# A change to a kernel

A Trainium2 kernel in Tile. Each change is traced through the code before it is run; then its result is given, and at the end why.

## The inputs

From the reference program:

~~~python
D_MODEL = 2048
BATCH = 1
SEQ = 256
DEPTH = 2
N_A_LAYERS = DEPTH // 2
N_B_LAYERS = DEPTH - N_A_LAYERS
SSM_GROUP = 16
SSM_GROUPS = D_MODEL // SSM_GROUP
SSM_STATE = 64
SCAN_CHUNK = 128
HEAD_DIM = 128
N_HEADS = D_MODEL // HEAD_DIM
DILATION_CFG = ((128, 1), (512, 4), (2048, 16))
N_GROUPS = len(DILATION_CFG)
ATTN_BLOCK = 128
D_FF = -(-8 * D_MODEL // (3 * 256)) * 256
EPS = 1e-6
RET_HEADS = 6
RET_W = RET_HEADS * HEAD_DIM
RET_CHUNK = 128
DIFF_HEADS = 4
DIFF_QK = HEAD_DIM // 2
DIFF_W = DIFF_HEADS * HEAD_DIM
Q_BLOCK = 128
LRU_W = 768
LRU_BLOCKS = 8
LRU_BW = LRU_W // LRU_BLOCKS
CONV_W = 4
LRU_C = 8.0
D_MIX = RET_W + DIFF_W + LRU_W
SPLIT_SIZES = (RET_W, RET_W, RET_W, RET_W,
               DIFF_W, DIFF_W, DIFF_W, DIFF_W,
               LRU_W, LRU_W)
D_IN = sum(SPLIT_SIZES)
ROPE_THETA = 10000.0
_drawn_inputs = setup_inputs
def setup_inputs(seed=0):
    out = dict(first_inputs(seed))
    for name, value in second_inputs(seed + 1).items():
        if name != "x":
            out[name + "_2"] = value
    return out
def setup_inputs(seed=0):
    import zlib
    import numpy as np
    out = dict(_drawn_inputs(seed))
    spreads = {}
    factors = {'mix_norm': 2.716,
     'ssm_a_re': 200.0,
     'kv_norm': 3.837,
     'k_norm': 8.0,
     'q_norm': 8.0,
     'diff_lambda_k1_2': 3.469,
     'diff_subln_g_2': 15.852,
     'lru_ba_2': 200.0,
     'lru_bx_2': 64.0,
     'lru_conv_b_2': 8.0,
     'lru_wa_2': 2.698,
     'post_norm_g_2': 3.33}
    for name, (base, spread) in spreads.items():
        noise = np.random.default_rng([zlib.crc32(name.encode()), seed]).standard_normal(out[name].shape)
        drawn = base * np.exp(spread * noise) if base else spread * noise
        out[name] = jnp.asarray(drawn.astype(out[name].dtype))
    for name, factor in factors.items():
        out[name] = (out[name] * factor).astype(out[name].dtype)
    return out
~~~

## The kernel

This version passes the check below. Parts that the changes do not touch are left out, as marked.

~~~python
import math
from contextlib import ExitStack
import concourse.bass as bass
import concourse.tile as tile
from concourse import mybir
from concourse._compat import with_exitstack
from concourse.masks import make_identity
F32 = mybir.dt.float32
F32R = mybir.dt.float32r
BF16 = mybir.dt.bfloat16
I32 = mybir.dt.int32
AF = mybir.ActivationFunctionType
ALU = mybir.AluOpType
AX = mybir.AxisListType
PSUM = bass.MemoryType.PSUM
EPS = 1e-6
D = 2048
KT = D // 128
WB = (2, 4)
VD, WD = 1, 1
class Ctx:
    pass
def load_unit(k, W, r0, nk, c0, cw):
    nc = k.nc
    raw = k.wraw.tile([128, 4, 512], F32, name="wraw")
# ... lines 26 to 30 left out
    for a in range(0, nk, 2):
        n = min(2, nk - a)
        hi = k.whi.tile([128, 2, 512], F32R, name="whi")
        lo = k.wlo.tile([128, 2, 512], F32R, name="wlo")
        nc.scalar.copy(hi[:, :n, :cw], raw[:, a:a + n, :cw])
        nc.vector.tensor_tensor(
            lo[:, :n, :cw], raw[:, a:a + n, :cw], hi[:, :n, :cw].bitcast(F32), ALU.subtract
        )
        for j in range(n):
            parts.append((hi[:, j, :cw], lo[:, j, :cw]))
    return parts
def gemm(k, xT, groups, W, c0, cw, ps=None):
    nc = k.nc
    xh, xl = xT
    if ps is None:
        ps = [k.psg.tile([128, 512], F32, name="psg") for _ in range(2)]
# ... lines 47 to 60 left out
def kgroups(n=KT, row0=0, kt0=0):
    return [[(kt0 + j, row0 + j * 128) for j in range(i, min(i + 4, n))] for i in range(0, n, 4)]
def split_transposed(k, src, dst, kts, gain=None):
    nc = k.nc
    hi, lo = dst
    for i0 in range(0, len(kts), 2):
        pt = k.psm.tile([128, 2, 256], F32, name="psm")
        pair = kts[i0:i0 + 2]
        for i, kt in enumerate(pair):
            for t in range(2):
                nc.tensor.transpose(pt[:, i, t * 128:(t + 1) * 128], src(t, i0 + i), k.ident)
        n = len(pair)
        if gain is None:
            h, l = hi[:, pair[0]:pair[0] + n, :], lo[:, pair[0]:pair[0] + n, :]
            nc.scalar.copy(h, pt[:, :n, :])
            nc.vector.tensor_tensor(l, pt[:, :n, :], h.bitcast(F32), ALU.subtract)
        else:
            for i, kt in enumerate(pair):
                gcol = gain[:, kt:kt + 1]
                nc.scalar.activation(hi[:, kt, :], pt[:, i, :], AF.Copy, scale=gcol)
                nc.vector.scalar_tensor_tensor(
                    lo[:, kt, :], pt[:, i, :], gcol, hi[:, kt, :].bitcast(F32), ALU.mult, ALU.subtract
                )
def act_pair(k, slot):
    p = k.act[slot]
    return (p.tile([128, KT, 256], F32R, name=f"act{slot}_hi"), p.tile([128, KT, 256], F32R, name=f"act{slot}_lo"))
def load_gain(k, vec):
    g = k.small.tile([128, KT], F32, name="gain")
    k.nc.scalar.dma_start(g, vec.rearrange("(k p) -> p k", p=128))
    return g
def rstd_of(k, ss, n, cols):
    nc = k.nc
    r = k.small.tile([128, 16], F32, name="rstd")
    nc.scalar.activation(r[:, :cols], ss, AF.Sqrt, scale=1.0 / n, bias=k.eps)
    nc.vector.reciprocal(r[:, :cols], r[:, :cols])
    return r
def x_stats(k):
    nc = k.nc
    ss = k.small.tile([128, 2], F32, name="ss")
    for t in range(2):
        part = k.small.tile([128, 4], F32, name="sspart")
        for n in range(4):
            junk = k.small.tile([128, 512], BF16, name="junk")
            nc.scalar.activation(junk, k.x[:, t, n * 512:(n + 1) * 512], AF.Square, accum_out=part[:, n:n + 1])
        nc.vector.tensor_reduce(ss[:, t:t + 1], part, AX.X, ALU.add)
    return rstd_of(k, ss, D, 2)
def x_transposed(k, gain, slot):
    xT = act_pair(k, slot)
    split_transposed(k, lambda t, kt: k.x[:, t, kt * 128:(kt + 1) * 128], xT, list(range(KT)), gain)
    return xT
@with_exitstack
def ffn(ctx, k, layer):
    nc, I = k.nc, k.I
    work = ctx.enter_context(k.tc.tile_pool(name="ffnw", bufs=2))
# ... lines 115 to 120 left out
    for s0 in range(0, nch, 4):
        n = min(4, nch - s0)
        mid = act_pair(k, 0)
        for c in range(s0, s0 + n):
            pg = gemm(k, xT, kgroups(), wgu, c * 512, 512)
            sil = []
            for t in range(2):
                s = work.tile([128, 512], F32, name="sil")
                nc.scalar.activation(s, pg[t], AF.Silu, scale=rstd[:, t:t + 1])
                sil.append(s)
            pu = gemm(k, xT, kgroups(), wgu, dff + c * 512, 512)
            m = work.tile([128, 2, 512], F32, name="midt")
# ... lines 133 to 135 left out
        for nn in range(4):
            pd = gemm(k, mid, kgroups(4 * n, s0 * 512), wd, nn * 512, 512)
            for t in range(2):
                xs = k.x[:, t, nn * 512:(nn + 1) * 512]
                nc.vector.tensor_tensor(xs, xs, pd[t], ALU.add)
def exp_col(k, pool, x):
    nc = k.nc
    n = pool.tile([128, 1], F32, name="ec_n")
    p = pool.tile([128, 1], F32, name="ec_p")
    ni = pool.tile([128, 1], I32, name="ec_i")
    nc.vector.tensor_scalar(x, x, 88.0, -87.0, ALU.min, ALU.max)
    nc.vector.tensor_scalar(n, x, math.log2(math.e), MAGIC, ALU.mult, ALU.add)
    nc.vector.tensor_scalar(n, n, -MAGIC, None, ALU.add)
    for c in (0.693359375, -2.12194440e-4):
        nc.vector.scalar_tensor_tensor(x, n, -c, x, ALU.mult, ALU.add)
    nc.vector.memset(p, 1.0 / math.factorial(8))
    for m in range(7, -1, -1):
        nc.vector.tensor_scalar(p, p, x, 1.0 / math.factorial(m), ALU.mult, ALU.add)
    nc.vector.tensor_scalar(n, n, 127.0, 8388608.0, ALU.add, ALU.mult)
    nc.vector.tensor_copy(ni, n)
    nc.vector.tensor_tensor(p, p, ni.bitcast(F32), ALU.mult)
    return p
def s5(k):
    nc, tc, I = k.nc, k.tc, k.I
    top = ExitStack()
    sA = top.enter_context(tc.tile_pool(name="s5a", bufs=1, side="right"))
    low = ExitStack()
    sB = low.enter_context(tc.tile_pool(name="s5b", bufs=1, side="right"))
    dr = top.enter_context(tc.tile_pool(name="s5d", bufs=1, space=bass.MemoryType.DRAM))
    ident = k.ident
    def cmul(out, t, a, b, c, d, sign, eng=None):
        e = eng or nc.vector
        e.tensor_tensor(out, a, b, ALU.mult)
        e.tensor_tensor(t, c, d, ALU.mult)
        e.tensor_tensor(out, out, t, ALU.add if sign > 0 else ALU.subtract)
    ar, ai = (sB.tile([128, 64], F32, name=n) for n in ("ar", "ai"))
    dt = sB.tile([128, 1], F32, name="dt")
    gain = sB.tile([128, 16], F32, name="s5gain")
    dsk = sB.tile([128, 16], F32, name="s5d")
    braw = k.x[:, 0, :].rearrange("p (r q h) -> p r q h", r=2, h=16)
    craw = k.x[:, 1, :].rearrange("p (r h q) -> p r h q", r=2, h=16)
    xs = sA.tile([64, 4, D], F32, name="S")
    xr = I["x"][0].rearrange("(c j) f -> c j f", j=4)
    nc.sync.dma_start(dt, I["ssm_log_dt"][0].rearrange("(g o) -> g o", o=1))
    nc.sync.dma_start(ai, I["ssm_a_im"][0])
    nc.sync.dma_start(ar, I["ssm_a_re"][0])
    nc.sync.dma_start(gain, I["mix_norm"][0].rearrange("(g h) -> g h", h=16))
    for j in range(4):
        nc.sync.dma_start(xs[:, j, :], xr[:, j, :])
    for r, n in enumerate(("re", "im")):
        nc.sync.dma_start(braw[:, r], I["ssm_b_" + n][0])
    nc.sync.dma_start(dsk, I["ssm_d"][0].rearrange("(g h) -> g h", h=16))
    for r, n in enumerate(("re", "im")):
        nc.sync.dma_start(craw[:, r], I["ssm_c_" + n][0])
    for r in range(2):
        nc.gpsimd.tensor_tensor(
            braw[:, r], braw[:, r], gain.unsqueeze(1).to_broadcast([128, 64, 16]), ALU.mult
        )
    pad = sA.tile([128, 2, 64, 2, 64], F32, name="pad")
    nc.gpsimd.memset(pad[64:128, 0], 0.0)
    nc.gpsimd.memset(pad[0:64, 1], 0.0)
    dtv = exp_col(k, sB, dt)
    lr, th, sn, cs, em, nr, den, w0, tq, ang, cre = (
        sB.tile([128, 64], F32, name="p_" + n)
        for n in ("lr", "th", "sn", "cs", "em", "nr", "den", "w0", "tq", "ang", "cre")
    )
    mag, cim = th, ang
    nc.vector.tensor_scalar(ang, ai, dtv, None, ALU.mult)
    reduce_angle(k, sB, ang, 64, wide=False)
    nc.vector.tensor_scalar(w0, ang, 0.5, None, ALU.mult)
    sincos(k, sB, ang, 64, sn, cs)
    nc.scalar.activation(w0, w0, AF.Sin)
    nc.vector.tensor_scalar(lr, ar, -1e-4, None, ALU.min)
    nc.vector.tensor_scalar(th, lr, dtv, 0.5, ALU.mult, ALU.mult)
    nc.scalar.activation(th, th, AF.Tanh)
    nc.vector.tensor_scalar(em, th, -1.0, 1.0, ALU.mult, ALU.add)
    nc.vector.reciprocal(em, em)
    nc.vector.scalar_tensor_tensor(em, th, 2.0, em, ALU.mult, ALU.mult)
    pw = sB.tile([128, 4, 2, 64], F32, name="pw")
    nc.vector.tensor_scalar(mag, em, 1.0, None, ALU.add)
    nc.vector.tensor_tensor(pw[:, 3, 0], mag, cs, ALU.mult)
    nc.vector.tensor_tensor(pw[:, 3, 1], mag, sn, ALU.mult)
    t2 = sB.tile([128, 2, 64], F32, name="t2")
    for o, a, e in ((2, 3, 1), (0, 2, 2)):
        ar_, ai_ = pw[:, a:a + e, 0], pw[:, a:a + e, 1]
        br_, bi_ = (pw[:, a, r].unsqueeze(1).to_broadcast([128, e, 64]) for r in range(2))
        cmul(pw[:, o:o + e, 0], t2[:, :e], ar_, br_, ai_, bi_, -1)
        cmul(pw[:, o:o + e, 1], t2[:, :e], ar_, bi_, ai_, br_, 1)
    nc.vector.scalar_tensor_tensor(w0, w0, -2.0, w0, ALU.mult, ALU.mult)
    nc.vector.tensor_tensor(nr, em, cs, ALU.mult)
    nc.vector.tensor_tensor(nr, nr, w0, ALU.add)
    ni = pw[:, 3, 1]
    cmul(den, tq, lr, lr, ai, ai, 1)
    nc.vector.reciprocal(den, den)
    cmul(cre, tq, nr, lr, ni, ai, 1)
    cmul(cim, tq, ni, lr, nr, ai, -1)
    nc.vector.tensor_tensor(cre, cre, den, ALU.mult)
    nc.vector.tensor_tensor(cim, cim, den, ALU.mult)
    pc = sB.tile([128, 2, 4, 64], F32, name="pc")
    t4 = sB.tile([128, 4, 64], F32, name="t4")
    def b1(a):
        return a.unsqueeze(1).to_broadcast([128, 4, 64])
    cmul(pc[:, 0], t4, pw[:, :, 0], b1(cre), pw[:, :, 1], b1(cim), -1)
    cmul(pc[:, 1], t4, pw[:, :, 0], b1(cim), pw[:, :, 1], b1(cre), 1)
    ss = sA.tile([64, 4], F32, name="ss")
    xn = sA.tile([64, 64, 2, 4, 16], F32, name="M")
    flat = xn.rearrange("p a b c d -> p (a b c d)")
    for j in range(4):
        nc.scalar.activation(flat[:, j * D:(j + 1) * D], xs[:, j, :], AF.Square, accum_out=ss[:, j:j + 1])
    rs = sA.tile([64, 4], F32, name="rs")
    nc.scalar.activation(rs, ss, AF.Sqrt, scale=1.0 / D, bias=k.eps[:64])
    nc.vector.reciprocal(rs, rs)
    for j in range(4):
        o, i = xn[:, :, :, j, :], xs[:, j, :].rearrange("p (a g h) -> p g a h", a=2, h=16)
        if j < 2:
            nc.scalar.activation(o, i, AF.Copy, scale=rs[:, j:j + 1])
        else:
            nc.vector.tensor_scalar(o, i, rs[:, j:j + 1], None, ALU.mult)
    def scatter(pt, dst, dve):
        for gh in range(2):
            for half in range(2):
                o, i = dst(slice(64 * gh, 64 * gh + 64), gh, half), pt[64 * half:64 * half + 64, :, 64 * gh:64 * gh + 64]
                if 2 * gh + half < dve:
                    nc.vector.tensor_copy(o, i)
                else:
                    nc.scalar.copy(o, i)
    def turn(src, dst, dve=0):
        pt = k.psm.tile([128, 4, 128], F32, name="psm")
        for i in range(4):
            nc.tensor.transpose(pt[:, i, :], src(i), ident)
        scatter(pt, dst, dve)
    def into_pad(ri, a):
        return lambda rows, gh, half: pad[rows, gh, :, ri, a + half:a + 8:2].rearrange("p g i -> p i g")
    U = sA.tile([128, 64, 64], F32, name="U")
    for g0 in range(0, 64, 8):
        pt = k.psm.tile([128, 8, 64], F32, name="psm")
        for i in range(8):
            nc.tensor.transpose(pt[:, i, :], xn[:, g0 + i].rearrange("p a c d -> p (a c d)"), ident[:64, :64])
        nc.scalar.copy(U[:, g0:g0 + 8, :], pt)
    A1 = sA.tile([128, 2, 64], F32, name="A1")
    A2 = sA.tile([128, 2, 64], F32, name="A2")
    pt = k.psm.tile([128, 128], F32, name="psm")
    nc.tensor.transpose(pt, pw[:, 0].rearrange("p r q -> p (r q)"), ident)
    for gh in range(2):
        rows = slice(64 * gh, 64 * gh + 64)
        for r in range(2):
            nc.scalar.copy(A1[rows, r], pt[0:64, rows])
            nc.scalar.activation(A2[rows, r], pt[64:128, rows], AF.Copy, scale=1.0 if r else -1.0)
    vpool = sB.tile([128, 2, 16, 64], F32, name="bb")
    for ri in range(2):
        for p0 in range(0, 64, 16):
            if p0 == 48:
                eng = nc.gpsimd
                vb = vpool[:, ri].rearrange("p a (j h) -> p a j h", j=4)
                t0 = sB.tile([128, 16, 4, 16], F32, name="s5tp")
            else:
                eng = nc.vector
                vb = sB.tile([128, 16, 4, 16], F32, name="vb", bufs=2)
                t0 = sB.tile([128, 16, 4, 16], F32, name="s5t", bufs=2)
            def b4(r):
                return braw[:, r, p0:p0 + 16, :].unsqueeze(2).to_broadcast([128, 16, 4, 16])
            def l4(r):
                return pc[:, r, :, p0:p0 + 16].rearrange("p j q -> p q j").unsqueeze(3).to_broadcast([128, 16, 4, 16])
            if ri == 0:
                cmul(vb, t0, b4(0), l4(0), b4(1), l4(1), -1, eng)
            else:
                cmul(vb, t0, b4(0), l4(1), b4(1), l4(0), 1, eng)
            vf = vb.rearrange("p (a q) j h -> p a (q j h)", q=2)
            for i0 in (0, 4):
                turn(lambda i: vf[:, i0 + i, :], into_pad(ri, p0 + 2 * i0), VD)
    S = sA.tile([128, 64, 2, 64], F32, name="S")
    nc.gpsimd.memset(S[:, 0], 0.0)
    for ri in range(2):
        for g0 in range(0, 64, 16):
            ps = [k.psg.tile([128, 8, 64], F32, name="psg") for _ in range(2)]
            for gh in range(2):
                for i in range(16):
                    nc.tensor.matmul(
                        ps[i // 8][64 * gh:64 * gh + 64, i % 8, :], pad[:, gh, g0 + i, ri, :], U[:, g0 + i, :],
                        start=True, stop=True,
                    )
            for i in range(2):
                g = g0 + 8 * i
                nc.scalar.copy(S[:, 1:64, ri, g:g + 8], ps[i][:, :, 0:63].rearrange("p g c -> p c g"))
    def bch(a):
        return a.unsqueeze(1).to_broadcast([128, 16, 64])
    wst = sA.tile([128, 8, 16, 64], F32, name="M")
    nc.scalar.mul(craw[:, 1], craw[:, 1], -1.0)
    for ri in range(2):
        for l in range(4):
            if l == 0:
                wb = craw[:, ri]
            else:
                wb = wst[:, 2 * (l - 1) + ri]
                t0 = sB.tile([128, 16, 64], F32, name="s5t", bufs=2)
                cr, ci = bch(pw[:, 4 - l, 0]), bch(pw[:, 4 - l, 1])
                if ri == 0:
                    cmul(wb, t0, craw[:, 0], cr, craw[:, 1], ci, 1)
                else:
                    cmul(wb, t0, craw[:, 1], cr, craw[:, 0], ci, -1)
            wf = wb.rearrange("p (a b) q -> p a (b q)", b=2)
            for i0 in (0, 4):
                turn(lambda i: wf[:, i0 + i, :], into_pad(ri, l * 16 + 2 * i0), WD)
    bb = sB.tile([128, 2, 16, 64], F32, name="bb")
    bv = braw.rearrange("p r q h -> p r h q")
    bT = wst[:, 6:8].rearrange("p r h q -> p (r h q)").rearrange("p (r h q) -> p r h q", r=2, h=16)
    for ri in range(2):
        t0 = sB.tile([128, 16, 64], F32, name="s5tp")
        cmul(bb[:, ri], t0, bv[:, 0], bch(cim if ri else cre), bv[:, 1], bch(cre if ri else cim), 1 if ri else -1, nc.gpsimd)
        bf = bb[:, ri].rearrange("p (a b) q -> p a (b q)", b=2)
        for i0 in (0, 4):
            turn(
# ... lines 348 to 350 left out
    dT = sA.tile([128, 2, 2, 8], F32, name="dT")
    eye = sA.tile([128, 16], F32, name="eye")
    nc.vector.tensor_tensor(dsk, dsk, gain, ALU.mult)
    pt = k.psm.tile([16, 128], F32, name="psm")
    nc.tensor.transpose(pt, dsk, ident)
    nc.gpsimd.memset(dT, 0.0)
    nc.gpsimd.memset(eye, 0.0)
    pv = pt.rearrange("p (a b q i) -> p a b q i", a=2, b=2, q=4)
    for q in range(4):
        r = slice(32 * q, 32 * q + 16)
        nc.scalar.copy(dT[r], pv[:, :, :, q, :])
        nc.gpsimd.tensor_copy(eye[r], ident[r, r])
    low.close()
    k.act = [k.ctx.enter_context(tc.tile_pool(name="acta", bufs=1))]
    load_x(k)
    M = sA.tile([128, 2, 64, 64], F32, name="M")
    nc.gpsimd.memset(M[:, 0], 0.0)
    zb = sA.tile([128, 512], BF16, name="zb")
    nc.gpsimd.memset(zb, 0.0)
    def bank(ps, start):
        nc.tensor.matmul(ps.rearrange("p a b -> p (a b)"), zb[:, 0:128], zb, start=start, stop=not start)
    for half in range(2):
        for gh in range(2):
            ps = k.psm.tile([128, 8, 64], F32, name="psm")
            bank(ps, True)
            for i in range(8):
                for r in range(2):
                    for q in range(4):
                        g = half * 32 + q * 8 + i
                        nc.tensor.matmul(
                            ps[32 * q:32 * q + 16, i, :], bT[:, r, :, g], pad[:, gh, g, r, :], start=False, stop=False
                        )
            bank(ps, False)
            kd = sA.tile([128, 8, 64], F32, name="kd", bufs=2)
            nc.scalar.copy(kd, ps)
            dg = sA.tile([128, 8, 16], F32, name="dg", bufs=2)
            nc.gpsimd.tensor_tensor(
                dg, eye.unsqueeze(1).to_broadcast([128, 8, 16]),
                dT[:, gh, half].unsqueeze(2).to_broadcast([128, 8, 16]), ALU.mult,
            )
            nc.gpsimd.tensor_tensor(kd[:, :, 0:16], kd[:, :, 0:16], dg, ALU.add)
            kp = dr.tile([16, 32, 64], F32, name=f"kp{half}{gh}")
            for q in range(4):
# ... lines 394 to 397 left out
    for a in (0, 32):
        gs = slice(a, a + 32)
        for c in range(1, 63):
            G, N = S[:, c, :, gs], S[:, c + 1, :, gs]
            t1 = sA.tile([128, 2, 32], F32, name=f"sc1_{a}", bufs=2)
            t2 = sA.tile([128, 2, 32], F32, name=f"sc2_{a}", bufs=2)
# ... lines 404 to 410 left out
    def own(kb):
        pool, nm = (k.psg, "psg") if kb < 4 else (k.psm, "psm")
        ps = pool.tile([128, 8, 64], F32, name=nm)
        bank(ps, True)
        for gh in range(2):
            rows = slice(64 * gh, 64 * gh + 64)
            for i in range(8):
                g = kb * 8 + i
                nc.tensor.matmul(ps[rows, i, :], U[rows, g, :], M[rows, 0, g, :], start=False, stop=False)
        return ps
    ys = [own(kb) for kb in range(early)]
    def states(kbs):
        for gh in range(2):
            rows = slice(64 * gh, 64 * gh + 64)
            for kb in kbs:
                for i in range(8):
                    for r in range(2):
                        g = kb * 8 + i
                        nc.tensor.matmul(
                            ys[kb][rows, i, :], S[:, :, r, g], pad[:, gh, g, r, :], start=False, stop=False
                        )
        for kb in kbs:
            bank(ys[kb], False)
    for kb in range(8):
        if kb >= early:
            ys.append(own(kb))
        if kb % 2 == 0 and kb < early:
            states((kb, kb + 1))
# ... lines 439 to 446 left out
        pt = k.psm.tile([128, 4, 2, 64], F32, name="psm")
        for l in range(4):
            nc.tensor.transpose(pt[:, l].rearrange("p a c -> p (a c)"), yg[:, l, fs], ident)
        for gh in range(2):
            hi = gT[0][:, gh * 8 + kb, :].rearrange("p (c l) -> p l c", l=4)
            lo = gT[1][:, gh * 8 + kb, :].rearrange("p (c l) -> p l c", l=4)
            nc.scalar.copy(hi, pt[:, :, gh])
            nc.vector.tensor_tensor(lo, pt[:, :, gh], hi.bitcast(F32), ALU.subtract)
    top.close()
    return gT
@with_exitstack
def glu(ctx, k, gT):
    nc = k.nc
    w = k.I["w_glu"][0]
    work = ctx.enter_context(k.tc.tile_pool(name="gluw", bufs=2))
    groups = [[(j, j * 128) for j in range(a, a + 4)] for a in (0, 8, 4, 12)]
    for n in range(4):
        pg = gemm(k, gT, groups, w, D + n * 512, 512)
        sig = []
        for t in range(2):
            s = work.tile([128, 512], F32, name="sig")
            nc.scalar.activation(s, pg[t], AF.Sigmoid)
            sig.append(s)
        pv = gemm(k, gT, groups, w, n * 512, 512)
        for t in range(2):
            nc.vector.tensor_tensor(sig[t], sig[t], pv[t], ALU.mult)
            xs = k.x[:, t, n * 512:(n + 1) * 512]
            nc.vector.tensor_tensor(xs, xs, sig[t], ALU.add)
HEADS = 16
HCH = 4
DIL = ((128, 1), (512, 4), (2048, 16))
def attn_slope(g, h):
    return 2.0 ** (-8.0 * (h * 3 + g + 1) / 48.0)
def head_norm(k, pool, ps, rstd):
    nc = k.nc
    kk = pool.tile([128, 2, 4, 128], F32, name="kk")
    ss = k.small.tile([128, 8], F32, name="hss")
    for t in range(2):
        nc.scalar.activation(kk[:, t].rearrange("p a b -> p (a b)"), ps[t], AF.Copy, scale=rstd[:, t:t + 1])
        for h in range(4):
            junk = k.small.tile([128, 128], F32, name="hjunk")
            nc.vector.scalar_tensor_tensor(
                junk, kk[:, t, h, :], 1.0, kk[:, t, h, :], ALU.mult, ALU.mult,
                accum_out=ss[:, t * 4 + h:t * 4 + h + 1],
            )
    r = rstd_of(k, ss, 128, 8)
    kf = kk.rearrange("p t h d -> p (t h) d")
    nc.vector.tensor_tensor(kf, kf, r[:, :8].unsqueeze(2).to_broadcast([128, 8, 128]), ALU.mult)
    return kk
def heads_transposed(k, pool, kk, gcol, name):
    nc = k.nc
    out = pool.tile([128, 4, 256], F32, name=name)
    for h0 in (0, 2):
        pt = k.psm.tile([128, 2, 256], F32, name="psm")
        for i in range(2):
            for t in range(2):
                nc.tensor.transpose(pt[:, i, t * 128:(t + 1) * 128], kk[:, t, h0 + i, :], k.ident)
        nc.scalar.activation(out[:, h0:h0 + 2, :], pt, AF.Copy, scale=gcol)
    return out
@with_exitstack
def attention(ctx, k):
    nc, I = k.nc, k.I
    p1 = ctx.enter_context(k.tc.tile_pool(name="at1", bufs=1))
    p2 = ctx.enter_context(k.tc.tile_pool(name="at2", bufs=2))
    dist = p1.tile([128, 3, 384], F32, name="dist")
    nc.scalar.dma_start(dist, k.C["c_dist"].rearrange("p (g c) -> p g c", g=3))
    kg = p1.tile([128, 1], F32, name="kg")
    nc.scalar.dma_start(kg, I["k_norm"].rearrange("(d o) -> d o", o=1))
    qg = p1.tile([128, 3], F32, name="qg")
# ... lines 516 to 518 left out
    xq, xkv = act_pair(k, 0), act_pair(k, 1)
    def xs(t, kt):
        return k.x[:, t, kt * 128:(kt + 1) * 128]
    split_transposed(k, xs, xkv, list(range(KT)), gkv)
    split_transposed(k, xs, xq, list(range(KT)), gq)
    rstd = x_stats(k)
    wkv, wq, wo = I["w_kv"], I["w_q"][0], I["w_o"][0]
    def project(hc):
# ... lines 527 to 530 left out
        for g in range(3):
            qq = head_norm(k, p2, gemm(k, xq, kgroups(), wq, g * 2048 + c0, 512), rstd)
            qT.append(heads_transposed(k, p2 if g == 0 else p1, qq, qg[:, g:g + 1], f"qT{g}"))
        vv = p2.tile([128, 2, 512], F32, name="vv")
        ps = gemm(k, xkv, kgroups(), wkv, 2048 + c0, 512)
        for t in range(2):
            nc.scalar.activation(vv[:, t, :], ps[t], AF.Copy, scale=rstd[:, t:t + 1])
        return kT, qT, vv
    def heads(hc, kT, qT, vv):
        ah = p1.tile([128, 4, 256], F32R, name="attT_hi")
        al = p1.tile([128, 4, 256], F32R, name="attT_lo")
        for h in range(4):
            s = p2.tile([128, 3, 384], F32, name="s")
            for g in range(3):
                ps = k.psm.tile([128, 512], F32, name="psm")
                nc.tensor.matmul(ps[:, 0:128], qT[g][:, h, 0:128], kT[:, h, 0:128], start=True, stop=True)
                nc.tensor.matmul(ps[:, 128:384], qT[g][:, h, 128:256], kT[:, h, :], start=True, stop=True)
                nc.vector.scalar_tensor_tensor(
                    s[:, g, :], dist[:, g, :], -attn_slope(g, hc * 4 + h), ps[:, 0:384], ALU.mult, ALU.add
                )
            nm = k.small.tile([128, 2], F32, name="nm")
            sm = k.small.tile([128, 2], F32, name="sm")
            spans = ((0, 128), (128, 384))
            for t, (a, b) in enumerate(spans):
                nc.vector.tensor_reduce(nm[:, t:t + 1], s[:, :, a:b], AX.XY, ALU.max)
            nc.vector.tensor_scalar(nm, nm, -1.0, None, ALU.mult)
            for t, (a, b) in enumerate(spans):
                nc.scalar.activation(
                    s[:, :, a:b], s[:, :, a:b], AF.Exp, bias=nm[:, t:t + 1], accum_out=sm[:, t:t + 1]
                )
            nc.vector.reciprocal(sm, sm)
            p = p2.tile([128, 384], F32, name="p")
# ... lines 563 to 566 left out
            pt = k.psm.tile([128, 512], F32, name="psm")
            for i in range(3):
                nc.tensor.transpose(pt[:, i * 128:(i + 1) * 128], p[:, i * 128:(i + 1) * 128], k.ident)
            pT = p2.tile([128, 384], F32, name="pT")
            nc.scalar.copy(pT, pt[:, :384])
            if h % 2 == 0:
                po = k.psm.tile([128, 2, 256], F32, name="psm")
            i = h % 2
            v0, v1 = vv[:, 0, h * 128:(h + 1) * 128], vv[:, 1, h * 128:(h + 1) * 128]
            nc.tensor.matmul(po[:, i, 0:128], v0, pT[:, 0:128], start=True, stop=True)
            nc.tensor.matmul(po[:, i, 128:256], v0, pT[:, 128:256], start=True, stop=False)
            nc.tensor.matmul(po[:, i, 128:256], v1, pT[:, 256:384], start=False, stop=True)
            if i == 1:
                nc.scalar.copy(ah[:, h - 1:h + 1, :], po)
                nc.vector.tensor_tensor(al[:, h - 1:h + 1, :], po, ah[:, h - 1:h + 1, :].bitcast(F32), ALU.subtract)
        return ah, al
    def output(hc, aT):
        for n in range(4):
            po = gemm(k, aT, kgroups(4, hc * 512), wo, n * 512, 512)
            for t in range(2):
                xs = k.x[:, t, n * 512:(n + 1) * 512]
                nc.vector.tensor_tensor(xs, xs, po[t], ALU.add)
    aT = None
    for hc in range(HCH):
# ... lines 591 to 594 left out
        if aT is None:
            aT = heads(hc, *pj)
        else:
            prev, aT = aT, heads(hc, *pj)
            output(hc - 1, prev)
    output(HCH - 1, aT)
TWO_PI = 2.0 * math.pi
MAGIC = 1.5 * 2.0 ** 23
CW = (6.28125, 0.0019350051879882812, 3.0199160050561733e-07)
def reduce_angle(k, pool, a, cols, wide=True):
    nc = k.nc
    n = pool.tile([128, cols], F32, name="ra_n")
# ... lines 607 to 612 left out
    nh = pool.tile([128, cols], F32, name="ra_h")
    nl = pool.tile([128, cols], F32, name="ra_l")
# ... lines 615 to 621 left out
def sincos(k, pool, a, cols, sin, cos):
    nc = k.nc
    clip = 3.1415925
    nc.vector.tensor_scalar(a, a, clip, -clip, ALU.min, ALU.max)
    nc.scalar.activation(sin, a, AF.Sin)
    c = pool.tile([128, cols], F32, name="sc_c")
    nc.vector.tensor_scalar(c, a, math.pi / 2, None, ALU.is_gt)
    nc.vector.scalar_tensor_tensor(c, c, -TWO_PI, a, ALU.mult, ALU.add)
    nc.vector.tensor_scalar(c, c, math.pi / 2, clip, ALU.add, ALU.min)
    nc.scalar.activation(cos, c, AF.Sin)
def rope_tables(k):
    nc = k.nc
    with k.tc.tile_pool(name="ropetmp", bufs=1) as tmp:
        pi = tmp.tile([128, 2], I32, name="posi")
        nc.scalar.dma_start(pi, k.I["positions_2"][0].rearrange("(t p) -> p t", p=128))
        pf = tmp.tile([128, 2], F32, name="posf")
        nc.vector.tensor_copy(pf, pi)
        inv = tmp.tile([128, 96], F32, name="inv")
        nc.scalar.dma_start(inv, k.C["c_inv"])
        a = tmp.tile([128, 192], F32, name="ang")
# ... lines 642 to 644 left out
        sn = tmp.tile([128, 2, 96], F32, name="sn")
        cs = tmp.tile([128, 2, 96], F32, name="cs")
        sincos(k, tmp, a, 192, sn.rearrange("p t n -> p (t n)"), cs.rearrange("p t n -> p (t n)"))
        out = []
        for o, n in ((0, 64), (64, 32)):
            c = k.const.tile([128, 2, 2, n], F32, name=f"rcos{n}")
            s = k.const.tile([128, 2, 2, n], F32, name=f"rsin{n}")
            for t in range(2):
                nc.vector.tensor_copy(c[:, t], cs[:, t, o:o + n].unsqueeze(1).to_broadcast([128, 2, n]))
                nc.vector.tensor_scalar(s[:, t, 0, :], sn[:, t, o:o + n], -1.0, None, ALU.mult)
                nc.vector.tensor_copy(s[:, t, 1, :], sn[:, t, o:o + n])
            out.append((c, s))
    return out
def lru_consts(k):
    nc = k.nc
    out = k.const.tile([96, 2, 8], F32, name="ls8")
    with k.tc.tile_pool(name="lsp", bufs=1) as tmp:
        lam = tmp.tile([96, 16], F32, name="lsl")
# ... lines 663 to 665 left out
        z = tmp.tile([96, 16], F32, name="lsz")
        q = tmp.tile([96, 16], F32, name="lsq")
        r = tmp.tile([96, 16], F32, name="lsr")
# ... lines 669 to 684 left out
def diff_lambdas(k):
    nc = k.nc
    out = k.const.tile([128, 2], F32, name="dlam")
    with k.tc.tile_pool(name="dlp", bufs=1) as tmp:
        e = tmp.tile([128, 2, 2], F32, name="dle")
        for i in (1, 2):
            ab = []
            for nm in ("q", "k"):
                a = tmp.tile([128, 2, 64], F32, name=f"dl{nm}{i}")
                src = k.I[f"diff_lambda_{nm}{i}_2"].rearrange("l d -> (l d)")
                nc.scalar.dma_start(a.rearrange("p l d -> p (l d)"), src.unsqueeze(0).to_broadcast([128, 128]))
                ab.append(a)
            nc.vector.tensor_tensor(ab[0], ab[0], ab[1], ALU.mult)
            nc.vector.tensor_reduce(e[:, i - 1, :], ab[0], AX.X, ALU.add)
# ... lines 699 to 703 left out
def lam_init(l):
    return 0.8 - 0.6 * math.exp(-0.3 * l)
def rope(k, pool, q, tab, heads, n):
    nc = k.nc
    c, s = tab
    for t in range(2):
        tmp = pool.tile([128, heads, 2, n], F32, name="ropet")
        qv = q[:, t, :heads * 2 * n].rearrange("p (h r n) -> p h r n", h=heads, r=2)
        for r in range(2):
            nc.vector.tensor_tensor(
                tmp[:, :, r, :], qv[:, :, 1 - r, :], s[:, t, r].unsqueeze(1).to_broadcast([128, heads, n]), ALU.mult
            )
        nc.vector.tensor_tensor(qv, qv, c[:, t].unsqueeze(1).to_broadcast([128, heads, 2, n]), ALU.mult)
        nc.vector.tensor_tensor(qv, qv, tmp, ALU.add)
def cols_transposed(k, pool, src, n, name):
    nc = k.nc
    out = pool.tile([128, n, 256], F32, name=name)
    for h0 in range(0, n, 2):
        pt = k.psm.tile([128, 2, 256], F32, name="psm")
        for i in range(2):
            for t in range(2):
                nc.tensor.transpose(
                    pt[:, i, t * 128:(t + 1) * 128], src[:, t, (h0 + i) * 128:(h0 + i + 1) * 128], k.ident
                )
        nc.scalar.copy(out[:, h0:h0 + 2, :], pt)
    return out
def rms_rows(k, o, heads):
    nc = k.nc
    ss = k.small.tile([128, 16], F32, name="rss")
    n = 2 * heads
    for t in range(2):
        for h in range(heads):
            junk = k.small.tile([128, 128], F32, name="hjunk")
            a = o[:, t, h * 128:(h + 1) * 128]
            nc.vector.scalar_tensor_tensor(
                junk, a, 1.0, a, ALU.mult, ALU.mult, accum_out=ss[:, t * heads + h:t * heads + h + 1]
            )
    r = rstd_of(k, ss[:, :n], 128, n)
    for t in range(2):
        ov = o[:, t, :].rearrange("p (h d) -> p h d", d=128)
        nc.vector.tensor_tensor(
            ov, ov, r[:, t * heads:(t + 1) * heads].unsqueeze(2).to_broadcast([128, heads, 128]), ALU.mult
        )
OFF = {}
# ... lines 748 to 753 left out
def mixer(ctx, k, l):
    nc, I, tc = k.nc, k.I, k.tc
    p1 = ctx.enter_context(tc.tile_pool(name="mx1", bufs=1))
    causal = p1.tile([128, 384], F32, name="causal")
# ... lines 758 to 762 left out
    mixed = p1.tile([128, 2, D], F32, name="mixed")
    def project(name, dst, func=AF.Copy):
        off, w = OFF[name]
        cw = 512 if w == 512 else 384
        for c in range(0, w, cw):
            ps = gemm(k, xT, kgroups(), win, off + c, cw)
            for t in range(2):
                nc.scalar.activation(dst[:, t, c:c + cw], ps[t][:, :cw], func, scale=rstd[:, t:t + 1])
    def gate(name, base, slot):
        w = OFF[name][1]
        g = buf(slot)
        project(name, g, AF.Silu)
        m = mixed[:, :, base:base + w]
        nc.vector.tensor_tensor(m, m, g[:, :, :w], ALU.mult)
    def lru(lx):
        cw_ = p1.tile([96, 4, 8], F32, name="convw")
        nc.scalar.dma_start(cw_, I["lru_conv_w_2"][l].rearrange("j (n p) -> p j n", p=96))
        vec = p1.tile([96, 3, 8], F32, name="lruv")
        for i, nm in enumerate(("lru_conv_b_2", "lru_ba_2", "lru_bx_2")):
            nc.scalar.dma_start(vec[:, i, :], I[nm][l].rearrange("(n p) -> p n", p=96))
        wg = p1.tile([96, 2, 8, 96], F32, name="in1")
        for i, nm in enumerate(("lru_wa_2", "lru_wx_2")):
            nc.scalar.dma_start(wg[:, i], I[nm][l].rearrange("n k j -> k n j"))
        b0 = k.act[l].tile([96, 2, 8, 256], F32, name=f"act{l}_hi")
        b1 = k.act[l].tile([96, 2, 8, 256], F32, name=f"act{l}_lo")
        xc, a2 = b0[:, 0], b0[:, 1]
        for n0 in range(0, 8, 2):
            pt = k.psm.tile([96, 2, 256], F32, name="psm")
            for i in range(2):
                for t in range(2):
                    nc.tensor.transpose(
                        pt[:, i, t * 128:(t + 1) * 128], lx[:, t, (n0 + i) * 96:(n0 + i + 1) * 96], k.ident
                    )
            for i in range(2):
                n = n0 + i
                c = xc[:, n, :]
                nc.scalar.activation(c, pt[:, i, :], AF.Identity, scale=cw_[:, 3, n:n + 1], bias=vec[:, 0, n:n + 1])
                for j in range(3):
                    sh = 3 - j
# ... lines 802 to 805 left out
        for n in range(8):
            pg = k.psm.tile([96, 2, 256], F32, name="psm")
            for i in range(2):
                nc.tensor.matmul(pg[:, i, :], wg[:, i, n, :], xc[:, n, :], start=True, stop=True)
                nc.scalar.activation(gates[i][:, n, :], pg[:, i, :], AF.Sigmoid, bias=vec[:, 1 + i, n:n + 1])
        r, gi = gates
        nc.vector.tensor_tensor(gi, gi, xc, ALU.mult)
        th = xc
        for n in range(8):
            nc.scalar.activation(th[:, n, :], r[:, n, :], AF.Tanh, scale=k.ls8[:, l, n:n + 1])
        for n in range(8):
            nc.scalar.activation(r[:, n, :], r[:, n, :], AF.Exp, scale=k.ls8[:, l, n:n + 1])
        nc.vector.tensor_tensor(a2, r, r, ALU.mult)
        f = "p n t -> p (n t)"
        nc.vector.scalar_tensor_tensor(
            th.rearrange(f), a2.rearrange(f), 1.0, th.rearrange(f), ALU.add, ALU.mult
        )
        nc.scalar.activation(th, th, AF.Sqrt, scale=-1.0)
        nc.vector.tensor_tensor(gi, gi, th, ALU.mult)
        for n in range(8):
            nc.vector.tensor_tensor_scan(a2[:, n, :], r[:, n, :], gi[:, n, :], 0.0, ALU.mult, ALU.add)
        for n0 in range(0, 8, 4):
            for t in range(2):
                pt = k.psm.tile([128, 4, 96], F32, name="psm")
                for i in range(4):
                    nc.tensor.transpose(pt[:, i, :], a2[:, n0 + i, t * 128:(t + 1) * 128], k.ident[:96, :96])
                nc.scalar.copy(
                    mixed[:, t, 1280 + n0 * 96:1280 + (n0 + 4) * 96], pt.rearrange("p a b -> p (a b)")
                )
    def retention(rq, rk, rv):
# ... lines 836 to 839 left out
        for h in range(6):
            decay = p1.tile([128, 384], F32, name="decay", bufs=2)
            nc.scalar.dma_start(decay, k.C["c_decay"][:, h * 384:(h + 1) * 384])
            ps = k.psm.tile([128, 512], F32, name="psm")
            nc.tensor.matmul(ps[:, 0:256], kT[:, h, 0:128], qT[:, h, :], start=True, stop=True)
            nc.tensor.matmul(ps[:, 256:384], kT[:, h, 128:256], qT[:, h, 128:256], start=True, stop=True)
            s = p1.tile([128, 384], F32, name="rs", bufs=2)
            nc.vector.tensor_tensor(s, ps[:, 0:384], decay, ALU.mult)
            po = k.psm.tile([128, 2, 128], F32, name="psm")
            v = [rv[:, t, h * 128:(h + 1) * 128] for t in range(2)]
            nc.tensor.matmul(po[:, 0, :], s[:, 0:128], v[0], start=True, stop=True)
            nc.tensor.matmul(po[:, 1, :], s[:, 128:256], v[0], start=True, stop=False)
            nc.tensor.matmul(po[:, 1, :], s[:, 256:384], v[1], start=False, stop=True)
            nc.scalar.copy(mixed[:, :, h * 128:(h + 1) * 128], po)
        rms_rows(k, mixed[:, :, 0:768], 6)
    def diff(dq, dk, dv):
# ... lines 856 to 860 left out
        for h in range(4):
            s = p1.tile([128, 2, 384], F32, name="ds", bufs=2)
            for c in range(2):
                ps = k.psm.tile([128, 512], F32, name="psm")
                a = slice(64 * c, 64 * c + 64)
                nc.tensor.matmul(ps[:, 0:128], qT[a, h, 0:128], kT[a, h, 0:128], start=True, stop=True)
                nc.tensor.matmul(ps[:, 128:384], qT[a, h, 128:256], kT[a, h, :], start=True, stop=True)
                nc.vector.tensor_tensor(s[:, c, :], ps[:, 0:384], causal, ALU.add)
            nm = k.small.tile([128, 2, 2], F32, name="dnm")
            sm = k.small.tile([128, 2, 2], F32, name="dsm")
            for t, (a, b) in enumerate(spans):
                nc.vector.tensor_reduce(nm[:, t, :], s[:, :, a:b], AX.X, ALU.max)
            nc.vector.tensor_scalar(nm, nm, -0.125, None, ALU.mult)
            for t, (a, b) in enumerate(spans):
                for c in range(2):
                    nc.scalar.activation(
                        s[:, c, a:b], s[:, c, a:b], AF.Exp, bias=nm[:, t, c:c + 1], scale=0.125,
                        accum_out=sm[:, t, c:c + 1],
                    )
            nc.vector.reciprocal(sm, sm)
            nc.vector.tensor_scalar(sm[:, :, 1], sm[:, :, 1], k.dlam[:, l:l + 1], None, ALU.mult)
            w = p1.tile([128, 384], F32, name="dw")
# ... lines 883 to 887 left out
            pt = k.psm.tile([128, 512], F32, name="psm")
            for i in range(3):
                nc.tensor.transpose(pt[:, i * 128:(i + 1) * 128], w[:, i * 128:(i + 1) * 128], k.ident)
            wT = p1.tile([128, 384], F32, name="rs", bufs=2)
            nc.scalar.copy(wT, pt[:, :384])
            po = k.psm.tile([128, 2, 128], F32, name="psm")
# ... lines 894 to 900 left out
        sg = p1.tile([128, 128], F32, name="subln")
# ... lines 902 to 906 left out
    def buf(i):
        return p1.tile([128, 2, 768], F32, name=f"in{i}")
# ... lines 909 to 922 left out
    def mixed_T(a, b):
        split_transposed(k, lambda t, i: mixed[:, t, a + i * 128:a + (i + 1) * 128], mT, list(range(a // 128, b // 128)))
# ... lines 925 to 931 left out
    y = k.act[1 - l].tile([128, 2, D], F32, name=f"act{1 - l}_lo")
    ss = k.small.tile([128, 2, 4], F32, name="yss")
    for n in range(4):
        po = gemm(k, mT, kgroups(), wout, n * 512, 512)
        for t in range(2):
            ys = y[:, t, n * 512:(n + 1) * 512]
            nc.vector.tensor_copy(ys, po[t])
            junk = k.small.tile([128, 512], BF16, name="junk")
            nc.scalar.activation(junk, po[t], AF.Square, accum_out=ss[:, t, n:n + 1])
    s1 = k.small.tile([128, 2], F32, name="ss")
    nc.vector.tensor_reduce(s1, ss, AX.X, ALU.add)
    r = rstd_of(k, s1, D, 2)
    pg = k.act[1 - l].tile([128, D], F32, name=f"act{1 - l}_hi")
# ... lines 945 to 951 left out
def load_x(k):
    for t in range(2):
        k.nc.scalar.dma_start(k.x[:, t, :], k.I["x"][0, t * 128:(t + 1) * 128, :])
def store_x(k):
    for t in range(2):
        for h in range(2):
            k.nc.sync.dma_start(
                k.out[0, t * 128:(t + 1) * 128, h * 1024:(h + 1) * 1024], k.x[:, t, h * 1024:(h + 1) * 1024]
            )
# ... lines 961 to 989 left out
def body(ctx, tc, I, C, out, parts=("s5", "ffn0", "attn", "ffn1", "mix0", "mix1")):
    nc = tc.nc
    k = Ctx()
    k.nc, k.tc, k.I, k.C, k.out = nc, tc, I, C, out
    const = ctx.enter_context(tc.tile_pool(name="const", bufs=1))
    k.psg = ctx.enter_context(tc.tile_pool(name="psg", bufs=4, space=PSUM))
    k.psm = ctx.enter_context(tc.tile_pool(name="psm", bufs=4, space=PSUM))
    k.ident = const.tile([128, 128], F32, name="ident")
    make_identity(nc, k.ident)
    k.eps = const.tile([128, 1], F32, name="eps")
    nc.vector.memset(k.eps, EPS)
    k.x = const.tile([128, 2, D], F32, name="x")
# ... lines 1002 to 1005 left out
    else:
        k.act = [ctx.enter_context(tc.tile_pool(name="acta", bufs=1))]
        load_x(k)
    k.wraw = ctx.enter_context(tc.tile_pool(name="wraw", bufs=WB[0]))
    k.whi = ctx.enter_context(tc.tile_pool(name="whi", bufs=WB[1]))
    k.wlo = ctx.enter_context(tc.tile_pool(name="wlo", bufs=WB[1]))
    k.act.append(ctx.enter_context(tc.tile_pool(name="actb", bufs=1)))
    k.small = ctx.enter_context(tc.tile_pool(name="small", bufs=2))
    k.const = ctx.enter_context(tc.tile_pool(name="const2", bufs=1))
# ... lines 1015 to 1030 left out
_OUT = ((1, 256, 2048), "float32")
def kernel(**inputs):
# ... lines 1033 to 1036 left out
    arrays, I, C = {}, {}, {}
    for group, given in ((I, inputs), (C, constants())):
        for name, value in given.items():
            a = np.ascontiguousarray(value)
            arrays[f"in_{name}"] = a
            group[name] = nc.dram_tensor(f"in_{name}", a.shape, mybir.dt.from_np(a.dtype), kind="ExternalInput").ap()
    out = nc.dram_tensor("out_0", _OUT[0], mybir.dt.from_np(np.dtype(_OUT[1])), kind="ExternalOutput").ap()
# ... lines 1044 to 1048 left out
~~~

## The check

Each version is built for the chip and then run in the instruction-level simulator with its race detector on. The run must end, and the outputs must be finite and agree with the reference within bounds. A version can fail by a data race, a semaphore race, a deadlock, NaN or inf, wrong values, a read of memory that it has not written, or a refusal by the build. The simulator fills memory that was never written with NaN and refuses most reads of bytes that still belong to an earlier tile. Tile gives a tile its slot at its first write; tiles of one tag take their slots in the order in which the code first writes them, while other ready work may be reordered; a deadlock over slots is found when the kernel is built.

## Change 1, to the kernel above

~~~diff
--- before.py
+++ after.py
@@ -193,7 +193,9 @@
         )
     pad = sA.tile([128, 2, 64, 2, 64], F32, name="pad")
     nc.gpsimd.memset(pad[64:128, 0], 0.0)
-    nc.gpsimd.memset(pad[0:64, 1], 0.0)
+    zero = sA.tile([64, 1], F32, name="zero")
+    nc.vector.memset(zero, 0.0)
+    nc.scalar.copy(pad[0:64, 1].rearrange("p a b c -> p (a b c)"), zero.to_broadcast([64, 64 * 128]))
     dtv = exp_col(k, sB, dt)
     lr, th, sn, cs, em, nr, den, w0, tq, ang, cre = (
         sB.tile([128, 64], F32, name="p_" + n)
@@ -232,25 +234,39 @@
     nc.vector.tensor_tensor(cre, cre, den, ALU.mult)
     nc.vector.tensor_tensor(cim, cim, den, ALU.mult)
     pc = sB.tile([128, 2, 4, 64], F32, name="pc")
-    t4 = sB.tile([128, 4, 64], F32, name="t4")
+    vpool = sB.tile([128, 2, 16, 64], F32, name="bb")
+    t4 = vpool[:, 0, 0:4]
     def b1(a):
         return a.unsqueeze(1).to_broadcast([128, 4, 64])
     cmul(pc[:, 0], t4, pw[:, :, 0], b1(cre), pw[:, :, 1], b1(cim), -1)
     cmul(pc[:, 1], t4, pw[:, :, 0], b1(cim), pw[:, :, 1], b1(cre), 1)
     ss = sA.tile([64, 4], F32, name="ss")
+    U = sA.tile([128, 64, 64], F32, name="U")
     xn = sA.tile([64, 64, 2, 4, 16], F32, name="M")
-    flat = xn.rearrange("p a b c d -> p (a b c d)")
+    junk = U[0:64].rearrange("p a b -> p (a b)")
     for j in range(4):
-        nc.scalar.activation(flat[:, j * D:(j + 1) * D], xs[:, j, :], AF.Square, accum_out=ss[:, j:j + 1])
+        nc.vector.tensor_copy(xn[:, :, :, j, :], xs[:, j, :].rearrange("p (a g h) -> p g a h", a=2, h=16))
+        nc.scalar.activation(junk[:, 0:D], xs[:, j, :], AF.Square, accum_out=ss[:, j:j + 1])
+    upt = []
+    for g0 in range(0, 64, 8):
+        pool, nm = (k.psg, "psg") if g0 < 32 else (k.psm, "psm")
+        pt = pool.tile([128, 8, 64], F32, name=nm)
+        for i in range(8):
+            nc.tensor.transpose(pt[:, i, :], xn[:, g0 + i].rearrange("p a c d -> p (a c d)"), ident[:64, :64])
+        upt.append(pt)
     rs = sA.tile([64, 4], F32, name="rs")
     nc.scalar.activation(rs, ss, AF.Sqrt, scale=1.0 / D, bias=k.eps[:64])
     nc.vector.reciprocal(rs, rs)
-    for j in range(4):
-        o, i = xn[:, :, :, j, :], xs[:, j, :].rearrange("p (a g h) -> p g a h", a=2, h=16)
-        if j < 2:
-            nc.scalar.activation(o, i, AF.Copy, scale=rs[:, j:j + 1])
-        else:
-            nc.vector.tensor_scalar(o, i, rs[:, j:j + 1], None, ALU.mult)
+    rx = sA.tile([64, 2, 4, 16], F32, name="rx")
+    nc.vector.tensor_copy(rx, rs.unsqueeze(1).unsqueeze(3).to_broadcast([64, 2, 4, 16]))
+    R = sA.tile([128, 64], F32, name="R")
+    pt = k.psm.tile([128, 64], F32, name="psm")
+    nc.tensor.matmul(pt, rx.rearrange("p a c d -> p (a c d)"), ident[:64, :64], start=True, stop=True)
+    nc.scalar.copy(R, pt)
+    for i in (4, 5, 6, 7, 0, 1, 2, 3):
+        nc.vector.tensor_tensor(
+            U[:, 8 * i:8 * i + 8, :], upt[i], R.unsqueeze(1).to_broadcast([128, 8, 64]), ALU.mult
+        )
     def scatter(pt, dst, dve):
         for gh in range(2):
             for half in range(2):
@@ -266,12 +282,6 @@
         scatter(pt, dst, dve)
     def into_pad(ri, a):
         return lambda rows, gh, half: pad[rows, gh, :, ri, a + half:a + 8:2].rearrange("p g i -> p i g")
-    U = sA.tile([128, 64, 64], F32, name="U")
-    for g0 in range(0, 64, 8):
-        pt = k.psm.tile([128, 8, 64], F32, name="psm")
-        for i in range(8):
-            nc.tensor.transpose(pt[:, i, :], xn[:, g0 + i].rearrange("p a c d -> p (a c d)"), ident[:64, :64])
-        nc.scalar.copy(U[:, g0:g0 + 8, :], pt)
     A1 = sA.tile([128, 2, 64], F32, name="A1")
     A2 = sA.tile([128, 2, 64], F32, name="A2")
     pt = k.psm.tile([128, 128], F32, name="psm")
@@ -281,7 +291,6 @@
         for r in range(2):
             nc.scalar.copy(A1[rows, r], pt[0:64, rows])
             nc.scalar.activation(A2[rows, r], pt[64:128, rows], AF.Copy, scale=1.0 if r else -1.0)
-    vpool = sB.tile([128, 2, 16, 64], F32, name="bb")
     for ri in range(2):
         for p0 in range(0, 64, 16):
             if p0 == 48:
~~~

### Trace

1. The diff, hunk by hunk.
 - a) The `gpsimd.memset(pad[0:64, 1], 0.0)` becomes `zero` (sA, [64, 1]), a `vector.memset` and a `scalar.copy` of a broadcast into `pad[0:64, 1]`.
 - b) `vpool` (sB, tag "bb") is created earlier. `t4` becomes the view `vpool[:, 0, 0:4]`, and its own tile disappears.
 - c) `U` (sA) is created earlier, and `junk` is a view of `U[0:64]`. `xn` (tag "M") is now filled with unscaled x by `vector.tensor_copy`, and the squares go to `junk`.
 - d) Eight transposed tiles `upt` are taken, four from `psg` and four from `psm`. Then come `rs`, the new `rx` [64, 2, 4, 16] and `R` [128, 64], a further `psm` tile `pt` [128, 64] with a matmul, a copy to `R`, and eight multiplies from `upt[i]` into `U`.
 - e) The old `U` block with its transposes and scalar copies is removed, and so is the old place of `vpool`.

2. Hunk a, the shapes. `pad` is [128, 2, 64, 2, 64], so `pad[0:64, 1]` is [64, 64, 2, 64], which flattens to 64 * 2 * 64 = 8192. The source is `zero.to_broadcast([64, 64 * 128])`, also 8192. Both start at partition 0. `zero` is written by `nc.vector.memset(zero, 0.0)` before the copy, and Tile orders the two through the tile. The other half, `pad[64:128, 0]`, keeps its memset. The later scatter writes rows 0:64 at gh 0 and rows 64:128 at gh 1, so the zero blocks remain disjoint from it. All zeros are in place, on a different engine.

3. Hunk b. `vpool` is [128, 2, 16, 64], so `vpool[:, 0, 0:4]` is [128, 4, 64], the shape of the former `t4`. `cmul(pc[:, 0], t4, ...)` writes `t4` in its second instruction before its third reads it. Could later use of `vpool` collide? At p0 == 48 GpSimd writes `vpool[:, ri]` through `vb`. That is the same tile, so the write-after-read on `t4` is tracked. The later `bb` is the next tile of tag "bb", first written after the last `vpool` accessor in code order. No collision arises.

4. Hunk c, data. For j = 0, `xn[:, :, :, 0, :]` is [64, 64, 2, 16] and the source, rearranged "p (a g h) -> p g a h" with a=2, h=16, is [64, 64, 2, 16]. For j = 3 the shapes are the same. The four passes cover all of `xn`, so no byte is unwritten when the transposes read it. `junk` flattens to 64 * 64 = 4096 elements and the writes use 0:2048, so they stay in bounds. Each square overwrites the last one on the same engine, and only `ss` is kept. `U` rows 0:64 get their real values later, and both writes are to one tile, so they are ordered.

5. Hunk d, the arithmetic. `rs` [64, 4] unsqueezed at 1 and 3 is [64, 1, 4, 1], broadcast to [64, 2, 4, 16]. The matmul has lhsT `rx` [64, 128] and rhs `ident[:64, :64]`, giving `pt[m, n] = rx[n, m]`, that is rs[n, j] with j the middle index of m = (a, j, h). The transposed tile has the same row index m and column n, so `upt[i] * R` equals the former scaled transpose up to rounding. The multiply has one PSUM input and one SBUF input, which VectorE may take. The values would be right if the instructions can run.

6. Hunk d, PSUM slots. Both pools have `bufs=4`: `k.psg = ... bufs=4, space=PSUM` and `k.psm = ... bufs=4, space=PSUM`. The skill page on PSUM gives 8 banks per partition, so 4 + 4 uses them all. The loop by hand:
 - g0 = 0: `psg`, upt[0], first psg slot.
 - g0 = 8, 16, 24: `psg`, upt[1], upt[2], upt[3], the other three psg slots.
 - g0 = 32: `g0 < 32` is false, so `psm`, upt[4], first psm slot.
 - g0 = 40, 48: `psm`, upt[5], upt[6].
 - g0 = 56: `psm`, upt[7], fourth psm slot.
 Each tile is [128, 8, 64] F32, 2048 bytes per partition, a full bank. Nothing reads any of the eight inside this loop; they are only appended. After the loop four of four `psm` slots are held.

7. Next comes `pt = k.psm.tile([128, 64], F32, name="psm")`, first written by `nc.tensor.matmul(pt, rx..., ident[:64, :64], start=True, stop=True)`. Is there a slot for it? It is the fifth live tile of that tag, so it needs one of upt[4..7] to be released. A release depends on all accessors of the tile. The accessors of upt[4] are its eight transposes and the multiply `U[:, 32:40, :], upt[4], R...`. The same holds for upt[5], upt[6] and upt[7], each with one multiply.

8. Can such a multiply run before the matmul? It reads `R`, and `R` is written only by `nc.scalar.copy(R, pt)`. That copy reads `pt`, which the matmul must write first. The chain is: matmul into `pt` waits for the release of a psm slot; the release waits for a multiply of upt[4..7]; that multiply waits for `R`; `R` waits for the matmul. The cycle closes.

9. Does anything open the cycle? The order `(4, 5, 6, 7, 0, 1, 2, 3)` frees psm tiles first, which helps tiles that come later, such as the `A1`/`A2` `pt`, but all eight multiplies read `R`. Freeing a psg slot would not help, since `pt` is in `k.psm`. The smaller shape [128, 64] does not help either, because PSUM tiles are padded to one bank and share the slots of the tag. Could `pt` be first written ahead of upt[7]? Tiles of one tag take their first writes in code order, and all four psm transposes stand before it. Could the tag differ? In the loop the variable is `pt` and the name `nm` is "psm"; in the new line they are again `pt` and "psm", so the tag is the same by either rule.

10. Remaining places. The removed block in hunk e had its own transposes and copies, each copy releasing a bank promptly; that release is what the new order no longer has. Space: `t4` leaves (1 KiB), while `zero`, `rx` (512 B) and `R` (256 B) come; `U` and "bb" only move. Growth is small. The readers of `U` (the matmuls with `pad` and those with `M`) stand after its new writers. None of these places fails sooner.

11. Weighing. The one fault found is the slot cycle of steps 6 to 8: four psm slots held by upt[4..7] while the statistic they all need goes through a fifth psm tile. It does not depend on timing, and slot allocation meets it while the kernel is built, before any value is computed. The other rewrites close cleanly. The forecast is a deadlock over PSUM slots at build time.

Verdict before the run: it deadlocks (chance of passing: 2 in 100).

### Result

The version deadlocked.

~~~text
DeadlockException: Deadlock detected!
Tile bb_953 (needed by I-955, InstTensorTensor from kernel.py::168) is waiting for a slot of tag 'bb' (without tag= or offset=, a tile's tag is its name) of pool 's5b' (bufs=1); all of that tag's slots are held by bb_192.
Tile psm_288 (needed by I-289, InstMatmult from kernel.py::264) is waiting for a slot of tag 'psm' (without tag= or offset=, a tile's tag is its name) of pool 'psm' (bufs=4); all of that tag's slots are held by psm_246, psm_255, psm_264, psm_273.
Tile vb_357 (needed by I-359, InstTensorTensor from kernel.py::168) is waiting for a slot of tag 'vb' (without tag= or offset=, a tile's tag is its name) of pool 's5b' (bufs=2); all of that tag's slots are held by vb_311, vb_334.
Tile s5tp_976 (needed by I-978, InstTensorTensor from kernel.py::169) is waiting for a slot of tag 's5tp' (without tag= or offset=, a tile's tag is its name) of pool 's5b' (bufs=1); all of that tag's slots are held by s5tp_954.
Tile s5t_426 (needed by I-428, InstTensorTensor from kernel.py::169) is waiting for a slot of tag 's5t' (without tag= or offset=, a tile's tag is its name) of pool 's5b' (bufs=2); all of that tag's slots are held by s5t_358, s5t_403.
Tile M_1019 (needed by I-1020, InstMemset from kernel.py::376) is waiting for a slot of tag 'M' (without tag= or offset=, a tile's tag is its name) of pool 's5a' (bufs=1); all of that tag's slots are held by M_783.
If the tiles on a line above must be live at the same time, raise bufs= for their tag or give some of them another tag.
  line 1053, in kernel: with tile.TileContext(nc) as tc:
~~~

## Trying a fix

Steps 6 to 8 found this fault. The message's psm_288, needed by I-289 (InstMatmult), is `pt` for `R`; its holders psm_246, psm_255, psm_264 and psm_273 are upt[4] to upt[7]. The other waiting tiles stand behind that cycle. The repair defers only upt[7] until `R` has been copied.

~~~diff
--- before.py
+++ after.py
@@ -249,5 +249,5 @@
         nc.scalar.activation(junk[:, 0:D], xs[:, j, :], AF.Square, accum_out=ss[:, j:j + 1])
     upt = []
-    for g0 in range(0, 64, 8):
+    def turn_up(g0):
         pool, nm = (k.psg, "psg") if g0 < 32 else (k.psm, "psm")
         pt = pool.tile([128, 8, 64], F32, name=nm)
@@ -255,4 +255,6 @@
             nc.tensor.transpose(pt[:, i, :], xn[:, g0 + i].rearrange("p a c d -> p (a c d)"), ident[:64, :64])
         upt.append(pt)
+    for g0 in range(0, 56, 8):
+        turn_up(g0)
     rs = sA.tile([64, 4], F32, name="rs")
     nc.scalar.activation(rs, ss, AF.Sqrt, scale=1.0 / D, bias=k.eps[:64])
@@ -264,4 +266,5 @@
     nc.tensor.matmul(pt, rx.rearrange("p a c d -> p (a c d)"), ident[:64, :64], start=True, stop=True)
     nc.scalar.copy(R, pt)
+    turn_up(56)
     for i in (4, 5, 6, 7, 0, 1, 2, 3):
         nc.vector.tensor_tensor(
~~~

Four psg and three psm tiles now precede `pt`, which takes the fourth psm slot. Its only reader, the copy to `R`, depends on none of the multiplies, so the slot returns for upt[7]; the list order and the values stay. Tile counts and SBUF sizes are unchanged by the patch. The remaining risk is a fault the deadlock hid. Chance of passing: 88 in 100.

The patched version passed the check.

The run confirms that deferring `upt[7]` opens the cycle and that the rest of the change, its SBUF total included, passes the check; the patched version was not run on a chip. The patch cures the fault. It gives up the overlap of one tile's eight transposes with the statistic, since they now wait for `R`. Giving `pt` a `psg` slot and deferring `upt[3]`, with its index in `upt` kept, is another place to mend, untested.

## Why change 1 failed

A tile that the shared factor passes through needs a slot that no reader of that factor has to release. The rule comes from the slots per tag in the message, `bufs=4`, and the code. Before the change the statistic took no PSUM tile: `xn` was scaled before its transposes, and each transposed tile was copied to `U` in its own iteration.

On a chip. The build stops while the instructions are being ordered, so no program exists and nothing reaches a chip.

The trace in hindsight. The forecast of a deadlock was right. Steps 6 to 8 decided it and hold. The message confirms the tag, the four holders and the waiting matmul; the chain through `R` is read from the code, and the patched version, which breaks it, passes. Step 9 rightly discards the multiply order and the smaller shape as ways out. The deadlock did not test the values of steps 2 to 5; the patched version keeps the same tiles and those lines, and it passed.

To carry over. When a change keeps tiles open until a computed factor is ready, and the factor itself passes through a tile of the same pool and tag, count the tiles of that tag held at that moment: if they already equal `bufs` and each is released only after a reader of that factor, the build deadlocks.
